# A change to a kernel

A Trainium2 kernel in raw Bass. Each change is traced through the code before it is run; then its result is given, and at the end why.

## The inputs

From the reference program:

~~~python
D_MODEL = 2048
BATCH = 1
SEQ = 256
DEPTH = 1
HEAD_DIM = 128
A_HEADS = 8
A_WIDTH = A_HEADS * HEAD_DIM
IDX_HEADS = 16
IDX_DIM = 64
TOPK_MAX = 256
B_HEADS = 4
B_WIDTH = B_HEADS * 2 * HEAD_DIM
Q_BLOCK = 128
ROPE_THETA = 10000.0
NORM_EPS = 1e-6
SUBLN_EPS = 1e-5
SPLIT_SIZES = (
    A_WIDTH, A_WIDTH, A_WIDTH, A_WIDTH,
    IDX_HEADS * IDX_DIM, IDX_DIM, IDX_HEADS,
    B_WIDTH, B_WIDTH, B_WIDTH, B_WIDTH,
    D_MODEL, D_MODEL,
)
IN_COLS = sum(SPLIT_SIZES)
kernel_name = 'hybrid_dsa_diffattn_gated_merge'
_drawn_inputs = setup_inputs
def setup_inputs(seed: int = 0) -> dict:
    key = jax.random.key(seed)
    ks = jax.random.split(key, 16)
    f32 = jnp.float32
    x = jax.random.normal(ks[0], (BATCH, SEQ, D_MODEL), f32)
    positions = jnp.broadcast_to(jnp.arange(SEQ, dtype=jnp.int32), (BATCH, SEQ))
    norm_gain = 1.0 + 0.02 * jax.random.normal(ks[1], (DEPTH, D_MODEL), f32)
    w_in = jax.random.normal(ks[2], (DEPTH, D_MODEL, IN_COLS), f32) * D_MODEL ** -0.5
    a_q_gain = 1.0 + 0.02 * jax.random.normal(ks[3], (DEPTH, HEAD_DIM), f32)
    a_k_gain = 1.0 + 0.02 * jax.random.normal(ks[4], (DEPTH, HEAD_DIM), f32)
    b_q_gain = 1.0 + 0.02 * jax.random.normal(ks[5], (DEPTH, HEAD_DIM), f32)
    b_k_gain = 1.0 + 0.02 * jax.random.normal(ks[6], (DEPTH, HEAD_DIM), f32)
    lambda_q1 = 0.1 * jax.random.normal(ks[7], (DEPTH, HEAD_DIM), f32)
    lambda_k1 = 0.1 * jax.random.normal(ks[8], (DEPTH, HEAD_DIM), f32)
    lambda_q2 = 0.1 * jax.random.normal(ks[9], (DEPTH, HEAD_DIM), f32)
    lambda_k2 = 0.1 * jax.random.normal(ks[10], (DEPTH, HEAD_DIM), f32)
    b_subln_gain = 1.0 + 0.02 * jax.random.normal(ks[11], (DEPTH, 2 * HEAD_DIM), f32)
    w_o_a = jax.random.normal(ks[12], (DEPTH, A_WIDTH, D_MODEL), f32) * A_WIDTH ** -0.5
    w_o_b = jax.random.normal(ks[13], (DEPTH, B_WIDTH, D_MODEL), f32) * B_WIDTH ** -0.5
    w_out = jax.random.normal(ks[14], (DEPTH, D_MODEL, D_MODEL), f32) * D_MODEL ** -0.5
    return {'x': x, 'positions': positions, 'norm_gain': norm_gain, 'w_in': w_in,
            'a_q_gain': a_q_gain, 'a_k_gain': a_k_gain, 'b_q_gain': b_q_gain, 'b_k_gain': b_k_gain,
            'lambda_q1': lambda_q1, 'lambda_k1': lambda_k1, 'lambda_q2': lambda_q2, 'lambda_k2': lambda_k2,
            'b_subln_gain': b_subln_gain, 'w_o_a': w_o_a, 'w_o_b': w_o_b, 'w_out': w_out}
def setup_inputs(seed=0):
    import zlib
    import numpy as np
    out = dict(_drawn_inputs(seed))
    spreads = {}
    factors = {'norm_gain': 4.18,
     'a_q_gain': 8.0,
     'a_k_gain': 8.0,
     'b_q_gain': 8.0,
     'b_k_gain': 8.0,
     'lambda_k1': 57.728,
     'lambda_q2': 7.039,
     'lambda_k2': 4.773,
     'b_subln_gain': 27.199,
     'lambda_q1': 8.0}
    for name, (base, spread) in spreads.items():
        noise = np.random.default_rng([zlib.crc32(name.encode()), seed]).standard_normal(out[name].shape)
        drawn = base * np.exp(spread * noise) if base else spread * noise
        out[name] = __import__('jax').numpy.asarray(drawn.astype(out[name].dtype))
    for name, factor in factors.items():
        out[name] = (out[name] * factor).astype(out[name].dtype)
    return out
~~~

## The kernel

This version passes the check below. Parts that the changes do not touch are left out, as marked.

~~~python
from contextlib import ExitStack
import concourse.bass as bass
from concourse import mybir
from concourse.alu_op_type import AluOpType as ALU
ACT = mybir.ActivationFunctionType
F32 = mybir.dt.float32
F32R = mybir.dt.float32r
I32 = mybir.dt.int32
P = 128
D = 2048
S = 256
RT = S // P
KT = D // P
HD = 128
IDX_HEADS, IDX_DIM = 16, 64
TOPK = S // 4
A_HEADS, B_HEADS = 8, 4
NORM_EPS, SUBLN_EPS = 1e-6, 1e-5
LAMBDA_INIT = 0.2
SCALE = HD ** -0.5
IDX_SCALE = IDX_HEADS ** -0.5 * IDX_DIM ** -0.5
CW = 512
X_CUTS = (0, 256, 512, 1024, 1536, 2048)
CK = 8
RING = 4
WARM_UP = (6, 2)
KIWI = IDX_DIM + IDX_HEADS
IDX_W = (384, 384, 256 + KIWI)
IDX_BLOCKS = tuple(w // P for w in IDX_W)
A_W = A_HEADS * HD
COL = {}
_at = 0
for _name, _width in (("qa", A_W), ("ka", A_W), ("va", A_W), ("ga", A_W), ("qi", A_W), ("kiwi", KIWI),
                      ("qb", A_W), ("kb", A_W), ("vb", A_W), ("gb", A_W), ("ma", D), ("mb", D)):
    COL[_name] = _at
    _at += _width
IN_COLS = _at
C_QK, C_V, C_G, C_M = 3, 11, 15, 19
C_O = 27
U_O = C_O * CK
U_W = U_O + 8 * 4
U_END = U_W + 4 * CK
C_INDEX = C_V + 1
U_TOPK = (C_INDEX + 4) * CK
U_A = U_TOPK + CK
U_B = U_A + 4 * A_HEADS
U_OGT = U_B + 8 * B_HEADS
assert U_OGT + 16 == U_O
NEG = -1.0e30
MARK = -3.0e38
# ... lines 51 to 53 left out
ROUND = 12582912.0
PI_BELOW = 3.1415925
HALF_PI = 1.5707963267948966
def chunk_width(c):
    return IDX_W[c] if c < C_QK else CW
def chunk_bank(c):
    return 2 * ((c + 1) % 2)
def build_layer(nc, x, positions, inv_freq, norm_gain, w_in, a_q_gain, a_k_gain, b_q_gain, b_k_gain,
                lambda_q1, lambda_k1, lambda_q2, lambda_k2, b_subln_gain, w_o_a, w_o_b, w_out, out):
    x_rows = x[0].rearrange("(r p) d -> p r d", p=P)
    out_rows = out[0].rearrange("(r p) d -> p r d", p=P)
    with ExitStack() as ctx:
        place = [-(-nc.sbuf_base // 64) * 64]
        def sb(name, shape, dt=F32, at=None):
            size = 4
            for n in shape[1:]:
                size *= n
            offset = place[0] if at is None else at
            if at is None:
                place[0] += -(-size // 64) * 64
                assert place[0] <= nc.sbuf_usable_end, (name, place[0])
            return nc.alloc_sbuf_tensor_at(name, shape, dt, offset=offset)
        def sem(name):
            return ctx.enter_context(nc.semaphore(name))
        raw = sb("raw", [P, RING, 2, CW])
        hi = sb("hi", [P, RING, 2, CW], F32R)
        lo = sb("lo", [P, RING, 2, CW], F32R)
        hT_hi = sb("hT_hi", [P, KT, S], F32R)
        hT_lo = sb("hT_lo", [P, KT, S], F32R)
        qk_at = place[0]
        qkT = sb("qkT", [P, 5 * 8, S])
        ogT_hi = sb("ogT_hi", [P, KT, S], F32R, at=qk_at)
        ogT_lo = sb("ogT_lo", [P, KT, S], F32R, at=qk_at + 4 * KT * S)
        QI, QA, KA, QB, KB = 0, 8, 16, 24, 32
        v = sb("v", [P, RT, 2 * A_W])
        g = sb("g", [P, RT, 2 * A_W])
        m = sb("m", [P, RT, 2 * D])
        xr = m[:, 0, :].rearrange("p (r d) -> p r d", r=RT)
        ident = sb("ident", [P, P])
        stage = sb("stage", [P, RT, CW])
        roped = sb("roped", [P, RT, CW])
        swapped = sb("swapped", [P, RT, CW])
        QB_COLS = 3 * P
        work_flat = [stage[:, :, :].rearrange("p r n -> p (r n)"),
                     roped[:, :, :].rearrange("p r n -> p (r n)"),
                     swapped[:, :, :].rearrange("p r n -> p (r n)")]
        masked = [work_flat[0][:, i * QB_COLS:(i + 1) * QB_COLS] for i in range(2)]
        probs = [work_flat[1][:, i * QB_COLS:(i + 1) * QB_COLS] for i in range(2)]
        probsT = [work_flat[2][:, i * QB_COLS:(i + 1) * QB_COLS] for i in range(2)]
        rel = masked + probs
        score = sb("score", [P, QB_COLS])
        bias_a = sb("bias_a", [P, QB_COLS])
        bias_b = sb("bias_b", [P, QB_COLS])
        kiT = sb("kiT", [P, S])
        w_idx = sb("w_idx", [P, RT, IDX_HEADS])
        sub_gain = sb("sub_gain", [P, 2 * HD])
        gain_rows = sb("gain_rows", [KT, P])
        gainT = sb("gainT", [P, KT])
        top8 = sb("top8", [P, 2, 8])
        pos_i = sb("pos_i", [P, RT], I32)
        pos_f = sb("pos_f", [P, RT])
        half = sb("half", [P, 8])
        small = sb("small", [P, 96])
        ss_x, ms_x, rstd = small[:, 0:2], small[:, 2:4], small[:, 4:6]
        ss_h, ms_h, r_h = small[:, 8:16], small[:, 16:24], small[:, 24:32]
        lam_s, lam_e, neg_lam = small[:, 32:34], small[:, 34:36], small[:, 36:37]
        max_s, neg_max, sum_p = small[:, 40:44], small[:, 44:48], small[:, 48:52]
        inv_p, mix = small[:, 52:56], small[:, 56:58]
        ss_o, ms_o, r_o, f_o = small[:, 60:62], small[:, 62:64], small[:, 64:66], small[:, 66:68]
        v0 = v[:, 0, :]
        gains = v0[:, 0:512].rearrange("p (i d) -> p i d", i=4)
        lams = v0[:, 512:1024].rearrange("p (i d) -> p i d", i=4)
        lam_prod = v0[:, 1024:1280].rearrange("p (i d) -> p i d", i=2)
        v1 = v[:, 1, :]
        freq = v1[:, 0:64]
        def phases(n):
            return v1[:, 64 + 128 * n:192 + 128 * n]
        ang, turns, red1, red2, red3, red4, absr, sin_t, cos_t, nsin_t = (phases(n) for n in range(10))
        kst = v1[:, 1408:1568].rearrange("p (r n) -> p r n", r=RT)
        k_cos = v1[:, 1568:1696].rearrange("p (r n) -> p r n", r=RT)
        k_swap = v1[:, 1696:1824].rearrange("p (r n) -> p r n", r=RT)
        kr = v0[:, 1280:1536].rearrange("p (r n) -> p r n", r=RT)
        tab_c = g[:, 0, 0:1024].rearrange("p (i r d) -> p i r d", i=4, r=RT)
        tab_s = g[:, 0, 1024:2048].rearrange("p (i r d) -> p i r d", i=4, r=RT)
        tab_ci = g[:, 1, 0:128].rearrange("p (r d) -> p r d", r=RT)
        tab_si = g[:, 1, 128:256].rearrange("p (r d) -> p r d", r=RT)
        ps = ctx.enter_context(nc.psum_tensor("ps", [P, 8, CW], F32))
        T0, S0 = 4, 6
        x_landed = [sem(f"x_landed_{i}") for i in range(len(X_CUTS) - 1)]
        consts_landed = sem("consts_landed")
        gain_landed = sem("gain_landed")
        raw_landed = [sem(f"raw_landed_{i}") for i in range(RING)]
        res_landed = sem("res_landed")
        out_landed = sem("out_landed")
        ident_ready = sem("ident_ready")
        causal_ready = sem("causal_ready")
        pool_wrote = sem("pool_wrote")
        hi_ready, lo_ready, unit_done = sem("hi_ready"), sem("lo_ready"), sem("unit_done")
        chunk_out, tail_out = sem("chunk_out"), sem("tail_out")
        split_T, split_hi, split_lo = sem("split_T"), sem("split_hi"), sem("split_lo")
        gainT_psum, gainT_ready = sem("gainT_psum"), sem("gainT_ready")
        reduced, sin_ready = sem("reduced"), sem("sin_ready")
        index_tables_ready, tables_ready = sem("index_tables_ready"), sem("tables_ready")
        lam_sums, lam_exps = sem("lam_sums"), sem("lam_exps")
        x_squares, rstd_ready = sem("x_squares"), sem("rstd_ready")
        h_squares, r_h_ready, rope_done = sem("h_squares"), sem("r_h_ready"), sem("rope_done")
        qk_transposed, qkT_ready = sem("qk_transposed"), sem("qkT_ready")
        idx_scores, idx_relu, idx_added = sem("idx_scores"), sem("idx_relu"), sem("idx_added")
        scores, neg_max_ready, probs_ready = sem("scores"), sem("neg_max_ready"), sem("probs_ready")
        probsT_psum, probsT_ready, heads_psum, og_ready = (sem("probsT_psum"), sem("probsT_ready"),
                                                           sem("heads_psum"), sem("og_ready"))
        mixed = sem("mixed")
        o_squares, r_o_ready = sem("o_squares"), sem("r_o_ready")
        gates_ready = sem("gates_ready")
        merged = sem("merged")
        last_rows = sem("last_rows")
        dve_wrote = sem("dve_wrote")
        block = ctx.enter_context(nc.Block())
        @block.sync
        def _(sp):
            def load_x(j):
                at = slice(X_CUTS[j], X_CUTS[j + 1])
                sp.dma_start(xr[:, :, at], x_rows[:, :, at]).then_inc(x_landed[j], 16)
            def load(slot, u, weights, k0, col, width=CW):
                if not isinstance(u, int) or u >= RING:
                    sp.wait_ge(lo_ready, u - (RING - 1))
                src = weights[0][k0 * P:(k0 + 2) * P, bass.ds(col, width)].rearrange("(k p) n -> p k n", p=P)
                sp.dma_start(raw[:, slot, :, 0:width], src).then_inc(raw_landed[slot], 16)
            def load_chunk(c, col, width=CW):
                for i in range(CK):
                    load(i % RING, c * CK + i, w_in, 2 * i, col, width)
# ... lines 185 to 201 left out
            with sp.Fori(0, 2) as branch:
                with sp.Fori(0, 4) as n:
                    load_chunk(C_QK + branch * 4 + n, branch * COL["qb"] + n * CW)
            for c, name in ((C_V, "va"), (C_V + 2, "vb"), (C_G, "ga"), (C_G + 2, "gb")):
                with sp.Fori(0, 2) as n:
                    load_chunk(n + c, n * CW + COL[name])
            with sp.Fori(0, 8) as n:
                load_chunk(n + C_M, n * CW + COL["ma"])
            def load_projections(n):
                for b, weights in enumerate((w_o_a, w_o_b)):
                    for i in range(4):
                        load(i, n * 8 + (U_O + 4 * b + i), weights, 2 * i, n * CW)
            load_projections(0)
            sp.wait_ge(split_lo, 16)
            sp.dma_start(g[:, :, :], x_rows).then_inc(res_landed, 16)
            with sp.Fori(1, 4) as n:
                load_projections(n)
            with sp.Fori(0, 4) as n:
                for i in range(CK):
                    load(i % RING, n * CK + (U_W + i), w_out, 2 * i, n * CW)
            for n in range(3):
                sp.wait_ge(tail_out, 8 + n + 1)
                sp.dma_start(out_rows[:, :, n * CW:(n + 1) * CW],
                             g[:, :, n * CW:(n + 1) * CW]).then_inc(out_landed, 16)
            for r in range(RT):
                sp.wait_ge(tail_out, 11 + r + 1)
                sp.dma_start(out_rows[:, r, 3 * CW:4 * CW], g[:, r, 3 * CW:4 * CW]).then_inc(out_landed, 16)
            sp.wait_ge(out_landed, 5 * 16)
        @block.gpsimd
        def _(pool):
            nc.gpsimd.memset(ident[:, :], 0.0).then_inc(pool_wrote, 1)
            nc.gpsimd.memset(bias_b[:, :], 0.0).then_inc(pool_wrote, 1)
            nc.gpsimd.memset(half[:, :], -0.5).then_inc(pool_wrote, 1)
            pool.wait_ge(pool_wrote, 3)
            nc.gpsimd.affine_select(out=ident[:, :], in_=ident[:, :], compare_op=ALU.not_equal, fill=1.0,
                                    base=0, pattern=[[-1, P]], channel_multiplier=1).then_inc(ident_ready, 1)
            for start in (0, 2 * P):
                blk = bias_b[:, start:start + P]
                last = nc.gpsimd.affine_select(out=blk, in_=blk, compare_op=ALU.is_ge, fill=NEG, base=0,
                                               pattern=[[-1, P]], channel_multiplier=1)
            last.then_inc(causal_ready, 1)
            wrote = [3]
            def mark(ins):
                ins.then_inc(pool_wrote, 1)
                wrote[0] = wrote[0] + 1
            def settle():
                pool.wait_ge(pool_wrote, wrote[0])
            tt, ts = nc.gpsimd.tensor_tensor, nc.gpsimd.tensor_scalar
            def root(out, mean, total, n, width, eps):
                mark(ts(mean, total, 1.0 / n, eps, ALU.mult, ALU.add))
                settle()
                return tt(out, mean, half[:, 0:width], ALU.pow)
            pool.wait_ge(consts_landed, 11 * 16)
            mark(nc.gpsimd.tensor_copy(pos_f[:, :], pos_i[:, :]))
            settle()
            for r in range(RT):
                mark(ts(ang[:, r * 64:(r + 1) * 64], freq, pos_f[:, r:r + 1], None, ALU.mult))
            settle()
            mark(ts(turns, ang, 1.0 / 6.283185307179586, ROUND, ALU.mult, ALU.add))
            settle()
            mark(ts(red1, turns, ROUND, None, ALU.subtract))
            settle()
            for source, part, left in ((ang, TWO_PI_1, red2), (red2, TWO_PI_2, red3), (red3, TWO_PI_3, red4)):
                mark(ts(turns, red1, -part, None, ALU.mult))
                settle()
                mark(tt(left, turns, source, ALU.add))
                settle()
            mark(ts(ang, red4, PI_BELOW, -PI_BELOW, ALU.min, ALU.max))
            settle()
            mark(ts(turns, ang, 0.0, None, ALU.max))
            mark(ts(red1, ang, 0.0, None, ALU.min))
            settle()
            tt(absr, turns, red1, ALU.subtract).then_inc(reduced, 1)
            pool.wait_ge(x_squares, 1)
            root(rstd, ms_x, ss_x, D, RT, NORM_EPS).then_inc(rstd_ready, 1)
            pool.wait_ge(sin_ready, 2)
            mark(ts(nsin_t, sin_t, -1.0, None, ALU.mult))
            settle()
            rows = [[t[:, r * 64:(r + 1) * 64] for t in (cos_t, nsin_t, sin_t)] for r in range(RT)]
            for r, (c_r, *s_r) in enumerate(rows):
                for b in range(2):
                    half_b = slice(b * 32, b * 32 + 32)
                    nc.gpsimd.tensor_copy(tab_ci[:, r, half_b], c_r[:, 0:64:2]).then_inc(index_tables_ready, 1)
                    nc.gpsimd.tensor_copy(tab_si[:, r, half_b], s_r[b][:, 0:64:2]).then_inc(index_tables_ready, 1)
            half_shape = [P, 4, HD // 2]
            for r, (c_r, *s_r) in enumerate(rows):
                for b in range(2):
                    half_b, other = slice(b * 64, b * 64 + 64), slice(64 - b * 64, 128 - b * 64)
# ... lines 290 to 294 left out
            for n in range(8):
                pool.wait_ge(h_squares, n + 1)
                root(r_h, ms_h, ss_h, HD, 8, NORM_EPS).then_inc(r_h_ready, 1)
            for h in range(B_HEADS):
                pool.wait_ge(o_squares, h + 1)
                root(r_o, ms_o, ss_o, 2 * HD, RT, SUBLN_EPS).then_inc(r_o_ready, 1)
        @block.tensor
        def _(pe):
            mm = nc.tensor.matmul
            def unit(u, slot, k0, s_hi, s_lo, bank, first, last, width=CW, rows_done=None):
                w_hi, w_lo = (t[:, slot, :, 0:width] for t in (hi, lo))
                pe.wait_ge(lo_ready, u + 1)
                order = [(j, r) for j in range(2) for r in range(RT)]
                if rows_done is not None:
                    order.sort(key=lambda jr: jr[1])
                for j, r in order:
                    a_hi = s_hi[:, k0 + j, r * P:(r + 1) * P]
# ... lines 312 to 318 left out
                ins.then_inc(unit_done, 1)
            def first_unit():
                tiles = [(j, r) for j in range(2) for r in range(RT)]
                for parts, operand, part in ((hi_ready, hT_hi, hi), (hi_ready, hT_lo, hi), (lo_ready, hT_hi, lo)):
                    pe.wait_ge(parts, 1)
                    for j, r in tiles:
                        ins = mm(ps[:, chunk_bank(0) + r, 0:IDX_W[0]], operand[:, j, r * P:(r + 1) * P],
                                 part[:, 0, j, 0:IDX_W[0]], start=part is hi and operand is hT_hi and j == 0,
                                 stop=False)
                ins.then_inc(unit_done, 1)
            def w_in_unit(c, i, bank, width=CW):
                if isinstance(c, int) and c == 0:
                    pe.wait_ge(split_lo, i + 1)
                    if i == 0:
                        first_unit()
                        return
                if i == 0 and (not isinstance(c, int) or c >= 2):
                    pe.wait_ge(chunk_out, c - 1)
                unit(c * CK + i, i % RING, 2 * i, hT_hi, hT_lo, bank, i == 0, i == CK - 1, width)
            def transpose_roped(n, blocks=4):
                pe.wait_ge(rope_done, n + 1)
                if not isinstance(n, int) or n > 0:
                    pe.wait_ge(qkT_ready, n)
                for b in range(blocks):
                    for r in range(RT):
                        o = ps[:, T0 + b // 2, (b % 2) * S + r * P:(b % 2) * S + (r + 1) * P]
                        ins = nc.tensor.transpose(o, roped[:, r, b * P:(b + 1) * P], ident[:, :])
                if isinstance(n, int) and n == C_QK - 1:
                    for r in range(RT):
                        ins = nc.tensor.transpose(ps[:, T0 + 1, r * P:(r + 1) * P], kr[:, r, :], ident[:, :])
                ins.then_inc(qk_transposed, 1)
            def transpose_step(rows, bank):
                for b in range(2):
                    for r in range(RT):
                        o = ps[:, bank, b * S + r * P:b * S + (r + 1) * P]
                        ins = nc.tensor.transpose(o, rows(b, r), ident[:, :])
                ins.then_inc(split_T, 1)
            def warm_up(count):
                for _ in range(count):
                    mm(ps[:, S0 + 1, 0:P], ident[:, :], ident[:, :], start=True, stop=True)
            pe.wait_ge(ident_ready, 1)
            warm_up(WARM_UP[0])
            pe.wait_ge(gain_landed, 16)
            nc.tensor.transpose(ps[:, 0, 0:KT], gain_rows[:, :], ident[0:KT, 0:KT]).then_inc(gainT_psum, 1)
            def transpose_x(n):
                if 256 * n in X_CUTS:
                    pe.wait_ge(x_landed[X_CUTS.index(256 * n)], 16)
                if n >= 4:
                    pe.wait_ge(split_lo, n - 3)
                transpose_step(lambda b, r: xr[:, r, (2 * n + b) * P:(2 * n + b + 1) * P], 4 + n % 4)
            transpose_x(0)
            transpose_x(1)
            warm_up(WARM_UP[1])
            for c in range(C_QK + 2):
                for i in range(CK):
                    if c == 0 and i in (1, 2, 3):
                        transpose_x(2 * i)
                        transpose_x(2 * i + 1)
                    if c == 1 and i == 0:
                        pe.wait_ge(gainT_ready, 1)
                    if c == 1 and i == 6:
                        pe.wait_ge(split_lo, 8)
                    if c >= 1 and i == 6:
                        transpose_roped(c - 1, IDX_BLOCKS[c - 1] if c <= C_QK else 4)
                    w_in_unit(c, i, chunk_bank(c), chunk_width(c))
            with pe.Fori(0, 3) as pair:
                for turn in range(2):
                    c = pair * 2 + (C_QK + 2 + turn)
                    for i in range(CK):
                        if i == 6:
                            transpose_roped(c - 1)
                        w_in_unit(c, i, chunk_bank(C_QK + 2 + turn))
            def index_scores(four):
                if four == 0:
                    pe.wait_ge(qkT_ready, C_V)
                else:
                    pe.wait_ge(idx_relu, 4 * four)
                for pair in range(2):
                    halves = [(slice(a * IDX_DIM, (a + 1) * IDX_DIM), T0 + 2 * pair + a) for a in range(2)]
                    for rows, bank in halves:
                        mm(ps[:, bank, 0:P], qkT[rows, QI + 2 * four + pair, 0:P], kiT[rows, 0:P],
                           start=True, stop=True)
                    for rows, bank in halves:
                        ins = mm(ps[:, bank, P:P + S], qkT[rows, QI + 2 * four + pair, P:S], kiT[rows, :],
                                 start=True, stop=True)
                ins.then_inc(idx_scores, 1)
            def qk_scores(q_block, k_block, bank):
                o = ps[:, bank, :]
                mm(o[:, 0:P], qkT[:, q_block, 0:P], qkT[:, k_block, 0:P], start=True, stop=True)
                mm(o[:, P:P + S], qkT[:, q_block, P:S], qkT[:, k_block, :],
                   start=True, stop=True).then_inc(scores, 1)
            def transpose_probs(src, head):
                for b in range(3):
                    ins = nc.tensor.transpose(ps[:, T0 + head % 2, b * P:(b + 1) * P],
                                              src[:, b * P:(b + 1) * P], ident[:, :])
                ins.then_inc(probsT_psum, 1)
            def weighted_values(pT, bank, col, width):
                o = ps[:, bank, :]
                mm(o[:, 0:width], pT[:, 0:P], v[:, 0, col:col + width], start=True, stop=True)
                mm(o[:, width:2 * width], pT[:, P:2 * P], v[:, 0, col:col + width], start=True, stop=False)
                mm(o[:, width:2 * width], pT[:, 2 * P:3 * P], v[:, 1, col:col + width],
                   start=False, stop=True).then_inc(heads_psum, 1)
            for c in range(C_V, C_O):
                for i in range(CK):
                    u = c * CK + i
                    if c == C_V and i == 6:
                        transpose_roped(C_V - 1)
                    if C_INDEX <= c < C_INDEX + 4 and i == 0:
                        index_scores(c - C_INDEX)
                    if U_A <= u < U_B:
                        h, step = divmod(u - U_A, 4)
                        if step == 0:
                            if h < 2:
                                pe.wait_ge(idx_relu, IDX_HEADS)
                                pe.wait_ge(qkT_ready, C_V)
                            else:
                                pe.wait_ge(og_ready, h - 1)
                            qk_scores(QA + h, KA + h, S0 + h % 2)
                        if step == 2:
                            pe.wait_ge(probs_ready, h + 1)
                            transpose_probs(probs[h % 2], h)
                        if step == 3:
                            pe.wait_ge(probsT_ready, h + 1)
                            weighted_values(probsT[h % 2], S0 + h % 2, h * HD, HD)
                    if U_B <= u < U_OGT:
                        h, step = divmod(u - U_B, 8)
                        if step == 0:
                            pe.wait_ge(og_ready, A_HEADS + h)
                            for n in range(2):
                                qk_scores(QB + 2 * h + n, KB + 2 * h + n, S0 + n)
                        if step == 4:
                            pe.wait_ge(mixed, h + 1)
                            transpose_probs(probs[0], h)
                        if step == 5:
                            pe.wait_ge(probsT_ready, A_HEADS + h + 1)
                            weighted_values(probsT[h % 2], S0, A_W + 2 * h * HD, 2 * HD)
                    if u >= U_OGT and i % 2 == 0:
                        n = (u - U_OGT) // 2
                        pe.wait_ge(og_ready, A_HEADS + B_HEADS)
                        if n >= 2:
                            pe.wait_ge(split_lo, 8 + n - 1)
                        transpose_step(lambda b, r: g[:, r, (2 * n + b) * P:(2 * n + b + 1) * P], T0 + n % 2)
                    w_in_unit(c, i, chunk_bank(c))
            def merged_step(n, half):
                if half == 0:
                    pe.wait_ge(merged, n + 1)
                pe.wait_ge(split_lo, n * 2 + (16 + half - 1))
                transpose_step(lambda b, r: stage[:, r, (2 * half + b) * P:(2 * half + b + 1) * P], T0 + half)
            def projections(n):
                for branch in range(2):
                    for i in range(4):
                        first = isinstance(n, int)
                        if not first and branch == 0 and i >= 2:
                            merged_step(n - 1, i - 2)
                        if i == 0 and first:
                            pe.wait_ge(chunk_out, C_O - 1 + branch)
                            pe.wait_ge(split_lo, 8 + 4 * (branch + 1))
                        if i == 0 and not first:
                            pe.wait_ge(tail_out, n * 2 + (branch - 1))
                        unit(n * 8 + (U_O + 4 * branch + i), i, 8 * branch + 2 * i, ogT_hi, ogT_lo, 2 * branch,
                             i == 0, i == 3)
            projections(0)
            with pe.Fori(1, 4) as n:
                projections(n)
            for n in range(4):
                for i in range(CK):
                    if n == 0 and i in (2, 3):
                        merged_step(3, i - 2)
                    if i == 0:
                        pe.wait_ge(tail_out, 6 + n + 1)
                    if n == 0 and i in (0, 6, 7):
                        pe.wait_ge(split_lo, {0: 22, 6: 23, 7: 24}[i])
                    unit(U_W + CK * n + i, i % RING, 2 * i, hT_hi, hT_lo, 2 * (n % 2), i == 0, i == CK - 1,
                         rows_done=last_rows if n == 3 and i == CK - 1 else None)
        @block.scalar
        def _(act):
            activation = nc.scalar.activation
            act.dma_start(gain_rows[:, :], norm_gain[0].rearrange("(k p) -> k p", p=P)).then_inc(gain_landed, 16)
            def split_hi_step(t, dst, k0, bank):
                act.wait_ge(split_T, t + 1)
                activation(dst[:, bass.ds(k0, 2), :], ps[:, bank, :].rearrange("p (k s) -> p k s", k=2),
                           ACT.Copy).then_inc(split_hi, 1)
            act.wait_ge(gainT_psum, 1)
            activation(gainT[:, :], ps[:, 0, 0:KT], ACT.Copy).then_inc(gainT_ready, 1)
            act.wait_ge(gainT_ready, 1)
            def x_hi(t):
                act.wait_ge(split_T, t + 1)
                for b in range(2):
                    k = 2 * t + b
                    ins = activation(hT_hi[:, k, :], ps[:, 4 + t % 4, b * S:(b + 1) * S], ACT.Copy,
                                     scale=gainT[:, k:k + 1])
                ins.then_inc(split_hi, 1)
            def make_hi(u, slot, turn, width=CW):
                act.wait_ge(raw_landed[slot], turn * 16 + 16)
                if not isinstance(u, int) or u >= RING:
                    act.wait_ge(unit_done, u - (RING - 1))
                activation(hi[:, slot, :, 0:width], raw[:, slot, :, 0:width], ACT.Copy).then_inc(hi_ready, 1)
            def make_hi_ahead(c, i):
                width = chunk_width(c + (i + RING) // CK) if isinstance(c, int) else CW
                make_hi(c * CK + (i + RING), i % RING, c * 2 + (i // RING + 1), width)
            def chunk_to(c, dst, func=ACT.Copy, bank=None, width=CW):
                bank = chunk_bank(c) if bank is None else bank
                act.wait_ge(unit_done, c * CK + CK)
                for r in range(RT):
                    ins = activation(dst(r), ps[:, bank + r, 0:width], func, scale=rstd[:, r:r + 1])
                if isinstance(c, int) and c == C_QK - 1:
                    for r in range(RT):
                        ins = activation(kst[:, r, :], ps[:, bank + r, width:width + KIWI], func,
                                         scale=rstd[:, r:r + 1])
                ins.then_inc(chunk_out, 1)
            def index_chunk(n):
                if n > 0:
                    act.wait_ge(rope_done, n)
                width = IDX_BLOCKS[n] * P
                chunk_to(n, lambda r: stage[:, r, 0:width], width=width)
            def qk_chunk(n, bank):
                act.wait_ge(rope_done, n)
                chunk_to(n, lambda r: stage[:, r, :], bank=bank)
                act.wait_ge(chunk_out, n + 1)
                for r in range(RT):
                    for h in range(4):
                        at = slice(h * HD, (h + 1) * HD)
                        j = 4 * r + h
                        ins = activation(swapped[:, r, at], stage[:, r, at], ACT.Square,
                                         accum_out=ss_h[:, j:j + 1])
                ins.then_inc(h_squares, 1)
            def qkT_out(n):
                act.wait_ge(qk_transposed, n + 1)
                activation(qkT[:, bass.ds((n - C_QK) * 4 + QA, 4), :],
                           ps[:, T0:T0 + 2, :].rearrange("p a (b s) -> p (a b) s", b=2),
                           ACT.Copy).then_inc(qkT_ready, 1)
            def index_T_out(n):
                act.wait_ge(qk_transposed, n + 1)
                first, blocks = QI + sum(IDX_BLOCKS[:n]), IDX_BLOCKS[n]
                ins = activation(qkT[:, first:first + blocks, :],
                                 ps[:, T0:T0 + 2, :].rearrange("p a (b s) -> p (a b) s", b=2)[:, 0:blocks],
                                 ACT.Copy)
                if n == C_QK - 1:
                    ins = activation(kiT[:, :], ps[:, T0 + 1, 0:S], ACT.Copy)
                ins.then_inc(qkT_ready, 1)
            for u in range(CK):
                x_hi(u)
                make_hi(u, u % RING, u // RING, IDX_W[0])
            for i in range(4, CK):
                if i in (4, 6):
                    r = (i - 4) // 2
                    junk = qkT[:, 8 * r:8 * r + 8, :].rearrange("p a b -> p (a b)")
                    ins = activation(junk, xr[:, r, :], ACT.Square, accum_out=ss_x[:, r:r + 1])
                    if r == RT - 1:
                        ins.then_inc(x_squares, 1)
# ... lines 569 to 594 left out
            def exps(tile, buf, n):
                act.wait_ge(neg_max_ready, tile + 1)
                for t, at in enumerate((slice(0, P), slice(P, QB_COLS))):
                    j = 2 * n + t
                    ins = activation(probs[buf][:, at], masked[buf][:, at], ACT.Exp, scale=SCALE,
                                     bias=neg_max[:, j:j + 1], accum_out=sum_p[:, j:j + 1])
                ins.then_inc(probs_ready, 1)
            def probsT_out(head, buf):
                act.wait_ge(probsT_psum, head + 1)
                activation(probsT[buf], ps[:, T0 + buf, 0:QB_COLS], ACT.Copy).then_inc(probsT_ready, 1)
            for c in range(C_V, C_O):
                for i in range(CK):
                    u = c * CK + i
                    if i == 0:
                        if c == C_V:
                            qk_chunk(c - 1, chunk_bank(c - 1))
                        elif c <= C_G:
                            at = (c - 1 - C_V) * CW
                            chunk_to(c - 1, lambda r: v[:, r, at:at + CW])
                        elif c <= C_M:
                            at = (c - 1 - C_G) * CW
                            chunk_to(c - 1, lambda r: g[:, r, at:at + CW], ACT.Silu)
                        else:
                            at = (c - 1 - C_M) * CW
                            chunk_to(c - 1, lambda r: m[:, r, at:at + CW],
                                     ACT.Sigmoid if c == C_O - 1 else ACT.Copy)
                    if c == C_V and i == 7:
                        qkT_out(c - 1)
                    if C_INDEX <= c < C_INDEX + 4 and i % 2 == 0:
# ... lines 624 to 627 left out
                        else:
                            act.wait_ge(rope_done, C_V)
                        activation(rel[h % 4], ps[:, T0 + h % 4, 0:QB_COLS], ACT.Relu).then_inc(idx_relu, 1)
                    if U_A <= u < U_B:
                        h, step = divmod(u - U_A, 4)
# ... lines 633 to 652 left out
                    if u >= U_OGT and i % 2 == 0:
                        n = (u - U_OGT) // 2
                        split_hi_step(8 + n, ogT_hi, 2 * n, T0 + n % 2)
                        if n >= 1 and n <= 6:
                            act.wait_ge(chunk_out, C_M + n)
                            part = m[:, :, (n - 1) * CW:n * CW]
                            activation(part, part, ACT.Sigmoid).then_inc(gates_ready, 1)
                    make_hi_ahead(c, i)
            def merged_hi(n, half):
                t = n * 2 + half
                split_hi_step(t + 16, hT_hi, t * 2, T0 + half)
            def tail_hi_ahead(n, i):
                make_hi(n * 8 + (U_O + i + RING), i % RING, n * 2 + (U_O // RING + i // RING + 1))
            chunk_to(C_O - 1, lambda r: m[:, r, 7 * CW:8 * CW], ACT.Sigmoid)
            for i in range(8):
                tail_hi_ahead(0, i)
# ... lines 669 to 678 left out
        def _(dve):
            tt, stt, ts = nc.vector.tensor_tensor, nc.vector.scalar_tensor_tensor, nc.vector.tensor_scalar
            wrote = [0]
            def mark(ins):
                ins.then_inc(dve_wrote, 1)
                wrote[0] = wrote[0] + 1
            def settle():
                dve.wait_ge(dve_wrote, wrote[0])
            def split_lo_step(t, dst, src_hi, k0, bank):
                dve.wait_ge(split_hi, t + 1)
                tt(dst[:, bass.ds(k0, 2), :], ps[:, bank, :].rearrange("p (k s) -> p k s", k=2),
                   src_hi[:, bass.ds(k0, 2), :].bitcast(F32), ALU.subtract).then_inc(split_lo, 1)
            def x_lo(t):
                dve.wait_ge(split_hi, t + 1)
                for b in range(2):
                    k = 2 * t + b
                    ins = stt(hT_lo[:, k, :], ps[:, 4 + t % 4, b * S:(b + 1) * S], gainT[:, k:k + 1],
                              hT_hi[:, k, :].bitcast(F32), ALU.mult, ALU.subtract)
                ins.then_inc(split_lo, 1)
            def make_lo(u, slot, width=CW):
                dve.wait_ge(hi_ready, u + 1)
                tt(lo[:, slot, :, 0:width], raw[:, slot, :, 0:width], hi[:, slot, :, 0:width].bitcast(F32),
                   ALU.subtract).then_inc(lo_ready, 1)
            def make_lo_ahead(c, i):
                width = chunk_width(c + (i + RING) // CK) if isinstance(c, int) else CW
                make_lo(c * CK + (i + RING), i % RING, width)
            def rope_products(n, width, cos_of, sin_of, rows, cols=CW):
                heads, hw = cols // width, width // 2
                src, cos_out, sin_out = (t[:, :, 0:cols].rearrange("p r (h d) -> p r h d", d=width)
                                         for t in (stage, roped, swapped))
                if 0 in rows and not (isinstance(n, int) and n == 0):
                    dve.wait_ge(qk_transposed, n)
                for r in rows:
                    c_tab = cos_of(r).unsqueeze(1).to_broadcast([P, heads, width])
                    mark(tt(cos_out[:, r], src[:, r], c_tab, ALU.mult))
# ... lines 714 to 717 left out
            def rope_sum(cols=CW):
                settle()
                tt(roped[:, :, 0:cols], roped[:, :, 0:cols], swapped[:, :, 0:cols], ALU.add).then_inc(rope_done, 1)
            def norm_rope(n, i_tab, step):
                if step == 0:
                    if isinstance(n, int) and n == C_QK:
                        dve.wait_ge(tables_ready, 4 * RT + 1)
                    dve.wait_ge(r_h_ready, n - (C_QK - 1))
                    src = stage[:, :, :].rearrange("p r (h d) -> p (r h) d", d=HD)
                    mark(tt(src, src, r_h.unsqueeze(2).to_broadcast([P, 8, HD]), ALU.mult))
                elif step == 1:
                    settle()
                    rope_products(n, HD, lambda r: tab_c[:, bass.ds(i_tab, 1), r, :].squeeze(1),
                                  lambda r: tab_s[:, bass.ds(i_tab, 1), r, :].squeeze(1), range(RT))
                else:
                    rope_sum()
            def index_rope(n, step):
                if step == 0:
                    dve.wait_ge(index_tables_ready, 4 * RT)
                    dve.wait_ge(chunk_out, n + 1)
                    rope_products(n, IDX_DIM, lambda r: tab_ci[:, r, :], lambda r: tab_si[:, r, :], range(RT),
                                  IDX_BLOCKS[n] * P)
                if n == C_QK - 1 and step == 0:
# ... lines 741 to 781 left out
            def masked_max(buf, bank, bias, n, tile):
                dve.wait_ge(scores, tile + 1)
                for t, at in enumerate((slice(0, P), slice(P, QB_COLS))):
                    j = 2 * n + t
                    mark(nc.vector.tensor_tensor_reduce(
                        out=masked[buf][:, at], in0=ps[:, bank, at], in1=bias[:, at], scale=1.0, scalar=MARK,
                        op0=ALU.add, op1=ALU.max, accum_out=max_s[:, j:j + 1]))
                settle()
                ts(neg_max[:, 2 * n:2 * n + 2], max_s[:, 2 * n:2 * n + 2], -SCALE, None,
                   ALU.mult).then_inc(neg_max_ready, 1)
            def topk_round():
                tiles = (slice(0, P), slice(P, QB_COLS))
                settle()
                for t, at in enumerate(tiles):
                    mark(nc.vector.max(top8[:, t], score[:, at]))
                settle()
                for t, at in enumerate(tiles):
                    mark(nc.vector.match_replace(score[:, at], top8[:, t], score[:, at], MARK))
            for c in range(C_V, C_O):
                for i in range(CK):
# ... lines 802 to 804 left out
                    if C_INDEX <= c < C_INDEX + 4 and i % 2 == 0:
# ... lines 806 to 809 left out
                        settle()
                        for t, at in enumerate((slice(0, P), slice(P, QB_COLS))):
                            ins = stt(score[:, at], rel[h % 4][:, at], w_idx[:, t, h:h + 1],
                                      (bias_b if h == 0 else score)[:, at], ALU.mult, ALU.add)
                            if t == 0:
                                mark(ins)
# ... lines 816 to 841 left out
                    if c == C_M and i in (1, 2):
                        r = i - 1
                        if r == 0:
                            dve.wait_ge(chunk_out, C_M)
                        part = g[:, r, A_W:2 * A_W].rearrange("p (h d) -> p h d", d=2 * HD)
                        mark(tt(part, part, sub_gain[:, :].unsqueeze(1).to_broadcast([P, B_HEADS, 2 * HD]), ALU.mult))
                    if U_B <= u < U_OGT:
# ... lines 849 to 852 left out
                        if step == 2:
# ... lines 854 to 861 left out
                            settle()
                            for t, at in enumerate((slice(0, P), slice(P, QB_COLS))):
                                ins = stt(probs[0][:, at], probs[1][:, at], mix[:, t:t + 1], probs[0][:, at],
                                          ALU.mult, ALU.add)
                            ins.then_inc(mixed, 1)
                        if step == 6:
# ... lines 868 to 870 left out
                            for t in range(RT):
                                at = A_W + h * 2 * HD
                                part = g[:, t, at:at + 2 * HD]
                                ins = stt(part, ps[:, S0, t * 2 * HD:(t + 1) * 2 * HD], f_o[:, t:t + 1], part,
                                          ALU.mult, ALU.mult)
                            ins.then_inc(og_ready, 1)
                    if u >= U_OGT and i % 2 == 0:
                        n = (u - U_OGT) // 2
                        split_lo_step(8 + n, ogT_lo, ogT_hi, 2 * n, T0 + n % 2)
                    make_lo_ahead(c, i)
            def add_residual(u, n):
                dve.wait_ge(unit_done, u)
                if n == 0:
                    dve.wait_ge(res_landed, 16)
                part = g[:, :, n * CW:(n + 1) * CW]
                bank = 2 * (n % 2)
                tt(part, ps[:, bank:bank + 2, :], part, ALU.add).then_inc(tail_out, 1)
            def gate_a(n):
                dve.wait_ge(unit_done, n * 8 + (U_O + 4))
                part = m[:, :, bass.ds(n * CW, CW)]
                tt(part, ps[:, 0:2, :], part, ALU.mult).then_inc(tail_out, 1)
            def gate_b_and_merge(n):
                dve.wait_ge(unit_done, n * 8 + (U_O + 8))
                a_part, b_part = (m[:, :, bass.ds(n * CW + b * D, CW)] for b in range(2))
                tt(b_part, ps[:, 2:4, :], b_part, ALU.mult).then_inc(tail_out, 1)
                dve.wait_ge(tail_out, n * 2 + 2)
                dve.wait_ge(split_T, n * 2 + 16)
                tt(stage[:, :, :], a_part, b_part, ALU.add).then_inc(merged, 1)
            def merged_lo(n, half):
                t = n * 2 + half
                split_lo_step(t + 16, hT_lo, hT_hi, t * 2, T0 + half)
            def tail_lo_ahead(n, i):
                make_lo(n * 8 + (U_O + i + RING), i % RING)
# ... lines 904 to 936 left out
_INS = ["x", "positions", "inv_freq", "norm_gain", "w_in", "a_q_gain", "a_k_gain", "b_q_gain", "b_k_gain",
        "lambda_q1", "lambda_k1", "lambda_q2", "lambda_k2", "b_subln_gain", "w_o_a", "w_o_b", "w_out"]
def kernel(**inputs):
# ... lines 940 to 947 left out
    for name in _INS:
        a = freqs if name == "inv_freq" else _np.ascontiguousarray(inputs[name])
        arrays[f"in_{name}"] = a
        args.append(nc.dram_tensor(f"in_{name}", a.shape, _mybir.dt.from_np(a.dtype), kind="ExternalInput").ap())
    args.append(nc.dram_tensor("out_0", (1, S, D), _mybir.dt.from_np(_np.dtype("float32")),
# ... lines 953 to 956 left out
~~~

## The check

Each version is built for the chip and then run in the instruction-level simulator with its race detector on. The run must end, and the outputs must be finite and agree with the reference within bounds. A version can fail by a data race, a semaphore race, a deadlock, NaN or inf, wrong values, a read of memory that it has not written, or a refusal by the build. The simulator fills memory that was never written with NaN and refuses most reads of bytes that still belong to an earlier tile.

## Change 1, to the kernel above

~~~diff
--- before.py
+++ after.py
@@ -86,11 +86,19 @@
         ogT_lo = sb("ogT_lo", [P, KT, S], F32R, at=qk_at + 4 * KT * S)
         QI, QA, KA, QB, KB = 0, 8, 16, 24, 32
         v = sb("v", [P, RT, 2 * A_W])
+        g_at = place[0]
         g = sb("g", [P, RT, 2 * A_W])
+        g_r = sb("g_r", [P, RT, 2 * A_W], F32R, at=g_at)
+        m_at = place[0]
         m = sb("m", [P, RT, 2 * D])
         xr = m[:, 0, :].rearrange("p (r d) -> p r d", r=RT)
+        m_r = sb("m_r", [P, RT, 2 * D], F32R, at=m_at)
+        xr_r = m_r[:, 0, :].rearrange("p (r d) -> p r d", r=RT)
         ident = sb("ident", [P, P])
+        ident_r = sb("ident_r", [P, P], F32R)
+        stage_at = place[0]
         stage = sb("stage", [P, RT, CW])
+        stage_r = sb("stage_r", [P, RT, CW], F32R, at=stage_at)
         roped = sb("roped", [P, RT, CW])
         swapped = sb("swapped", [P, RT, CW])
         QB_COLS = 3 * P
@@ -234,7 +242,9 @@
             nc.gpsimd.memset(half[:, :], -0.5).then_inc(pool_wrote, 1)
             pool.wait_ge(pool_wrote, 3)
             nc.gpsimd.affine_select(out=ident[:, :], in_=ident[:, :], compare_op=ALU.not_equal, fill=1.0,
-                                    base=0, pattern=[[-1, P]], channel_multiplier=1).then_inc(ident_ready, 1)
+                                    base=0, pattern=[[-1, P]], channel_multiplier=1).then_inc(pool_wrote, 1)
+            pool.wait_ge(pool_wrote, 4)
+            nc.gpsimd.tensor_copy(ident_r[:, :], ident[:, :]).then_inc(ident_ready, 1)
             for start in (0, 2 * P):
                 blk = bias_b[:, start:start + P]
                 last = nc.gpsimd.affine_select(out=blk, in_=blk, compare_op=ALU.is_ge, fill=NEG, base=0,
@@ -351,7 +361,7 @@
                 for b in range(2):
                     for r in range(RT):
                         o = ps[:, bank, b * S + r * P:b * S + (r + 1) * P]
-                        ins = nc.tensor.transpose(o, rows(b, r), ident[:, :])
+                        ins = nc.tensor.transpose(o.bitcast(F32R), rows(b, r), ident_r[:, :])
                 ins.then_inc(split_T, 1)
             def warm_up(count):
                 for _ in range(count):
@@ -365,7 +375,7 @@
                     pe.wait_ge(x_landed[X_CUTS.index(256 * n)], 16)
                 if n >= 4:
                     pe.wait_ge(split_lo, n - 3)
-                transpose_step(lambda b, r: xr[:, r, (2 * n + b) * P:(2 * n + b + 1) * P], 4 + n % 4)
+                transpose_step(lambda b, r: xr_r[:, r, (2 * n + b) * P:(2 * n + b + 1) * P], 4 + n % 4)
             transpose_x(0)
             transpose_x(1)
             warm_up(WARM_UP[1])
@@ -457,13 +467,13 @@
                         pe.wait_ge(og_ready, A_HEADS + B_HEADS)
                         if n >= 2:
                             pe.wait_ge(split_lo, 8 + n - 1)
-                        transpose_step(lambda b, r: g[:, r, (2 * n + b) * P:(2 * n + b + 1) * P], T0 + n % 2)
+                        transpose_step(lambda b, r: g_r[:, r, (2 * n + b) * P:(2 * n + b + 1) * P], T0 + n % 2)
                     w_in_unit(c, i, chunk_bank(c))
             def merged_step(n, half):
                 if half == 0:
                     pe.wait_ge(merged, n + 1)
                 pe.wait_ge(split_lo, n * 2 + (16 + half - 1))
-                transpose_step(lambda b, r: stage[:, r, (2 * half + b) * P:(2 * half + b + 1) * P], T0 + half)
+                transpose_step(lambda b, r: stage_r[:, r, (2 * half + b) * P:(2 * half + b + 1) * P], T0 + half)
             def projections(n):
                 for branch in range(2):
                     for i in range(4):
~~~

### Trace

1. Hunks in order.
 - Allocation: `g_at`, `m_at` and `stage_at` are recorded. `g_r`, `m_r` and `stage_r` are F32R names over the bytes of `g`, `m` and `stage`. `xr_r` is a view of `m_r`. `ident_r` [P, P] is the one new allocation.
 - Pool: the `affine_select` on `ident` now increments `pool_wrote` in place of `ident_ready`. `pool.wait_ge(pool_wrote, 4)` follows, then a `tensor_copy` into `ident_r` that increments `ident_ready`.
 - `transpose_step`: the output is bitcast to F32R and the identity is `ident_r`. It touches PSUM banks 4 to 7 and `split_T`.
 - `transpose_x`, the gated-head transposes and `merged_step`: sources become `xr_r`, `g_r` and `stage_r`.

2. Does the space still fit?
 - raw, hi and lo take 3 x 16384 = 49152; hT_hi and hT_lo 32768, giving 81920; qkT 40960, giving 122880; v 16384 and g 16384, giving 155648; m 32768, giving 188416.
 - ident 512; stage, roped and swapped 12288, giving 201216; score and the two biases 4608, giving 205824; kiT 1024, giving 206848.
 - w_idx 128, sub_gain 1024, gain_rows 512, five padded 64-byte tensors 320, small 384, giving 209216.
 - With `ident_r` the sum is 209728, against about 212992 usable by the Trainium skill's SBUF page. That leaves 3264 bytes if the base adds nothing large. The start of `nc.sbuf_base` is not printed, but growth is only 512 bytes.

3. Do the aliases cover the right bytes? `g_at = place[0]` is read just before `g` is placed. Sizes are multiples of 64 and `place[0]` starts rounded, so `g` lands at `g_at`. The same holds for `m_at` and `stage_at`. With `at=` given, `place[0]` does not move. `xr_r` slices `m_r[:, 0, :]` exactly as `xr` slices `m`. The addresses agree.

4. Who writes those bytes before the F32R reads?
 - `xr_r`: `sp.dma_start(xr[...])` writes, and `transpose_x` waits `x_landed[...]` at 16 when 256*n is a cut. n = 0, 1, 2, 4, 6 meet a wait. n = 3 lies inside the cut 512 to 1024 already waited for at n = 2, and n = 5 and 7 likewise.
 - `g_r`: the gated products increment `og_ready`, and PE waits for `A_HEADS + B_HEADS`.
 - `stage_r`: `gate_b_and_merge` increments `merged`, and `merged_step` waits `n + 1` at half 0.
 - No write goes through the F32R name, so the values are not pre-rounded as `hi` is. Whether an F32R transpose keeps all 32 bits, and whether the builder objects, is not settled by a printed line. The Trainium skill's PSUM page says that transposes write the input dtype uncast, which favours exact movement. No finding rests on this.

5. Is `ident_r` ready for PE, and is `ident` still ready? The copy is issued after `pool_wrote` reaches 4, so the select into `ident` has completed. `ident_ready` rises when the copy completes. `pe.wait_ge(ident_ready, 1)` precedes `warm_up` and every transpose. Both identities are complete. The copy is an SBUF to SBUF Pool instruction over 4-byte elements, so PSUM access is not involved.

6. What does the extra `pool_wrote` increment do to later counts? The start of the Pool stream gives memset `ident` 1, memset `bias_b` 2, memset `half` 3, select on `ident` 4. The copy goes to `ident_ready` and the `bias_b` selects end at `causal_ready`. So `pool_wrote` is 4 at this point. The next line is unchanged: `wrote = [3]`. Before the change the count was 3 there, because the select incremented `ident_ready`. The Python count is now one below the semaphore.

7. First trip by hand. `mark(nc.gpsimd.tensor_copy(pos_f[:, :], pos_i[:, :]))` sets `wrote` to 4; its completion takes the semaphore to 5. `settle()` emits `pool.wait_ge(pool_wrote, 4)`. That value was already reached before the `ident_r` copy was issued, since the same engine waited for it. The wait therefore never covers the `pos_f` copy. Next, `ts(ang[...], freq, pos_f[:, r:r + 1], None, ALU.mult)` reads `pos_f`. Could `pool.wait_ge(consts_landed, 11 * 16)` order it? No: it stands before the copy and concerns DMAs.

8. A middle trip. The two `ang` marks make `wrote` 6, with completions 6 and 7. `settle()` waits 6, which the first of the two meets; the half for r = 1 is not covered. `ts(turns, ang, ...)` reads all of `ang`. Then `wrote` is 7 against completion 8, and `red1` reads `turns` behind a wait for 7. In the three-part reduction each `tt(left, turns, source, ALU.add)` follows its own `turns` product with a wait one short. Every dependent pair has the writer immediately before the reader, which is the one instruction the wait misses.

9. The last trips. `root` marks `mean`, settles and then reads `mean` with `pow`. For `rstd`, for all eight `r_h` and all four `r_o`, the settle is met before the `mean` write has incremented. Lines 290 to 294 are left out and could contain marks, but they come after the first faulty pairs and cannot repair those.

10. Is some other order enough? The Trainium skill's GPSIMD page says that consecutive Pool instructions are no barrier between the Q7 cores, and that completion gates only what waits on the semaphore. Each core there serves its own 16 partitions, and these ops read the partitions they write, so a core's own share goes in its own order and the numbers could come out right on silicon. That does not give the completion wait a race check asks for: between the `pos_f` write and its read no wait is met by that write's increment.

11. Could the shift make a deadlock or a semaphore race instead? Every threshold is lower than the true total, so no wait starves. All `pool_wrote` increments come from one engine in queue order, so the fault lies in the memory ordering it leaves open.

12. PE neighbours. `transpose_step` writes bank columns `b * S + r * P`, 512 columns in all, as before. Reuse waits on `split_lo` are untouched, and readers address `ps` as F32 over the same four-byte words. The banks close.

13. Weighing. The aliases, bank reuse, identity readiness and space hold by printed lines; F32R exactness remains a lesser uncertainty. The certain fault is the stale `wrote = [3]`: on every schedule, the first `settle()` waits for a value already reached, and `ang` reads `pos_f` with nothing ordering it after the copy. The forecast is a data race on Pool, first at `pos_f`, with a smaller chance that the detector accepts same-queue order or that the builder objects to the F32R reads.

Verdict before the run: it fails with a data race (chance of passing: 14 in 100).

### Result

The version failed with a data race.

~~~text
RaceCondition: Single-core race (core 0)
READ(pos_f_78) without proper synchronization with prior op WRITE(pos_f_78) which is Pool instruction #13, but this READ is only synchronized with Pool instructions through #9.
Prior Instruction I-784 :  PL TensorCopy wait:S[consts_landed]>=176 out=[dt.float32@pos_f_78_set:[[2, 128], [1, 2]]] in=[dt.int32@pos_i_77_set:[[2, 128], [1, 2]]]  update:S[pool_wrote]++1
Current Instruction I-786 :  PL TensorScalarPtr wait:S[pool_wrote]>=4 out=[dt.float32@v_57_set+2112:[[4096, 128], [1, 64]]] in=[dt.float32@v_57_set+2048:[[4096, 128], [1, 64]], dt.float32@pos_f_78_set:[[2, 128], [1, 1]]] op0=AluOpType.mult reverse0=False op1=AluOpType.bypass reverse1=False apply_transpose=False is_tensor_scalar_addr=False is_scalar_tensor_tensor=False is_tensor_tensor_scan=False negate_second_output=False  update:S[pool_wrote]++1
~~~

## Trying a fix

Step 7 found it. Pool I-786 waits `pool_wrote` >= 4, while I-784, the `pos_f` copy (Pool instruction #13), takes that semaphore to 5; the read is covered only through #9. A repair can start `wrote` at 4, which corrects every later `settle()` too.

~~~diff
--- before.py
+++ after.py
@@ -251,5 +251,5 @@
                                                pattern=[[-1, P]], channel_multiplier=1)
             last.then_inc(causal_ready, 1)
-            wrote = [3]
+            wrote = [4]
             def mark(ins):
                 ins.then_inc(pool_wrote, 1)
~~~

With `wrote` starting at 4, the `pos_f` mark makes it 5 and `settle()` waits for 5, which only that copy supplies; later printed marks keep the two counts equal, so no wait starves. The patch adds no bytes. What may still be hidden is the F32R transposes: their sources in `xr_r`, `g_r` and `stage_r` are not rounded, and if bits are lost the outputs or the top-k choice may move. That is the main remaining risk. Chance of passing: 85 in 100.

The patched version passed the check.

The run confirms that counting from 4 clears the reported race and that no second fault stops the check; the patched version was not run on a chip. It cures the fault and gives up no part of the change. It shows the F32R transposes accepted and the outputs within bounds, not that they are exact to the bit. That every later `settle()` is corrected rests partly on left-out lines 290 to 294.

## Why change 1 failed

Where a semaphore wait is all that orders a read after its writer, the wait must be for a value that cannot be reached before the writer has completed; the code and the message give this rule. Before the change, three memsets incremented `pool_wrote` and the select did not, so the seed of 3 matched. Harm on a chip is not run and unclear: the Trainium skill's GPSIMD page describes stale reads across different cores, while both operands here start at partition 0.

The trace in hindsight. Steps 6 and 7 decided it, and they hold.

Step 8 is false in "Every dependent pair has the writer immediately before the reader". The final `tt(absr, turns, red1, ALU.subtract)` reads `turns`, which has the `red1` write between, so a wait one short still covers `turns`; `red1` is the uncovered operand. The `ang` half for r = 0 is covered likewise, as the step itself says.

Step 9's `r_h` and `r_o` claims rest partly on left-out lines. The pass of the patched version settles that the space of step 2 fits and that the builder accepts the F32R reads of step 4. On exactness it shows only that the simulated outputs stay within bounds.

To carry over. When an added or rerouted increment goes to a semaphore whose later waits come from a hand-seeded Python count, recount the increments before that seed and compare the first wait with the value its writer will supply.
